# A change to a kernel

A Trainium2 kernel in raw Bass. Each change is traced through the code before it is run; then its result is given, and at the end why.

## The inputs

From the reference program:

~~~python
D_MODEL = 1024
BATCH = 1
SEQ = 256
DEPTH = 2
GRID_W = 64
CTX_LEN = 256
NA_HEAD_DIM = 64
NA_HEADS = (D_MODEL // 2) // NA_HEAD_DIM
NA_WIDTH = NA_HEADS * NA_HEAD_DIM
NA_KH = 8
NA_KW = 16
ML_HEAD_DIM = 128
ML_HEADS = (D_MODEL // 2) // ML_HEAD_DIM
ML_WIDTH = ML_HEADS * ML_HEAD_DIM
ML_CHUNK = 128
ML_GATE_CAP = 15.0
AB_IN_WIDTH = 3 * NA_WIDTH + 4 * ML_WIDTH + 4 * ML_HEADS
RW_HEAD_DIM = 64
RW_HEADS = D_MODEL // RW_HEAD_DIM
RW_DECAY_LORA = 64
RW_AAA_LORA = 64
RW_GATE_LORA = 160
RW_GN_EPS = 64e-5
D_FF = 4 * D_MODEL
ROPE_BASE = 10000.0
NORM_EPS = 1e-6
N_EVEN = (DEPTH + 1) // 2
N_ODD = DEPTH // 2
BLOCK = 128
D_FF_2 = 2816
EPS = 1e-6
SB_HEADS = 8
SB_HEAD_DIM = 64
SB_WIDTH = SB_HEADS * SB_HEAD_DIM
SG_GROUPS = 8
SG_GROUP_DIM = 64
SG_WIDTH = SG_GROUPS * SG_GROUP_DIM
SG_CHUNK = 128
EVEN_IN = 3 * SB_WIDTH + 2 * SG_WIDTH
EVEN_MIX = SB_WIDTH + SG_WIDTH
MLA_HEADS = 16
MLA_NOPE = 64
MLA_ROPE = 32
MLA_QK = MLA_NOPE + MLA_ROPE
MLA_V = 64
MLA_Q_LORA = 512
def setup_inputs(seed=0):
    out = dict(first_inputs(seed))
    for name, value in second_inputs(seed + 1).items():
        if name != "x":
            out[name + "_2"] = value
    return out
def setup_inputs(seed=0):
    import zlib
    import numpy as np
    out = dict(_drawn_inputs(seed))
    spreads = {}
    factors = {'na_q_norm': 8.0,
     'na_k_norm': 8.0,
     'na_rpb': 8.0,
     'ml_head_norm': 8.0,
     'rw_w1': 8.0,
     'rw_w2': 8.0,
     'rw_a0': 7.715,
     'rw_lnx_w': 6.427,
     'rw_lnx_b': 8.0,
     'ffn_pre_norm_2': 5.851,
     'mix_norm_2': 4.069,
     'sgu_ln_gain_2': 8.0,
     'sgu_ln_bias_2': 8.0,
     'mla_q_lora_gain_2': 8.0,
     'mla_kv_lora_gain_2': 8.0,
     'mla_q_gain_2': 8.0,
     'mla_k_gain_2': 8.0,
     'xmem_norm_2': 8.0,
     'xmem_mem_norm_2': 8.0,
     'xmem_q_gain_2': 8.0,
     'xmem_k_gain_2': 8.0,
     'ffn_post_norm_2': 7.003}
    for name, (base, spread) in spreads.items():
        noise = np.random.default_rng([zlib.crc32(name.encode()), seed]).standard_normal(out[name].shape)
        drawn = base * np.exp(spread * noise) if base else spread * noise
        out[name] = jnp.asarray(drawn.astype(out[name].dtype))
    for name, factor in factors.items():
        out[name] = (out[name] * factor).astype(out[name].dtype)
    return out
~~~

## The kernel

This version passes the check below. Parts that the changes do not touch are left out, as marked.

~~~python
from contextlib import ExitStack
import numpy as np
import concourse.bass as bass
from concourse import mybir
ALU = mybir.AluOpType
ACT = mybir.ActivationFunctionType
F32 = mybir.dt.float32
F32R = mybir.dt.float32r
I32 = mybir.dt.int32
AX = mybir.AxisListType
P = 128
T = 256
# ... lines 13 to 27 left out
    col, key = np.arange(P)[:, None] % GRID_W, np.arange(GRID_W)[None, :]
# ... lines 29 to 63 left out
    at, out = 0, {}
# ... lines 65 to 82 left out
    def wait_ge(self, sem, value):
        if self.passed.get(sem.name, 0) < value:
            self.eng.wait_ge(sem, value)
            self.passed[sem.name] = value
def bidir_dual_stack(nc, a, out, scratch_mod, scratch_rpb, noted):
    const_at, n_const = constant_columns()
    with ExitStack() as ctx:
# ... lines 90 to 96 left out
        def stage(side, name):
            stages[side.name] = name
# ... lines 99 to 103 left out
        def up(side, event=None):
            name = f"{stages[side.name]}_by_{side.name}"
            own[side.name] = (add(name, 1, event), count[name])
            return own[side.name][0], 1
        def landing(event):
            return add("landed_" + str(event).replace(" ", "_"), 16, ("dma", event))
        def latest(side):
            return own[side.name]
        def when(event):
            if noted is None:
                return sem("uncounted"), 1
            name, value = noted[event]
            return sem(name), value
        def also(event, same):
            now[event] = now[same]
        def bank(b, tile):
            last, tiles[b] = tiles.get(b), tile
            return (sem("setup_by_pe"), 0) if last is None else when(("read", last))
        x = sb("x", [P, 2, D])
        cx = sb("cx", [P, 2, D])
        sc = sb("sc", [P, 6, 512])
# ... lines 125 to 131 left out
        half = sb("half", [P, 64])
# ... lines 133 to 142 left out
        psum = ctx.enter_context(nc.psum_tensor("psum", [P, 8, 512], F32))
# ... lines 144 to 146 left out
        def area(at, *shape, rounded=False):
            n = int(np.prod(shape))
            v = (arena_parts if rounded else arena)[:, at:at + n]
            if len(shape) == 1:
                return v
            names = "abcde"[:len(shape)]
            return v.rearrange(f"p ({' '.join(names)}) -> p {' '.join(names)}",
                               **{k: s for k, s in zip(names[1:], shape[1:])})
# ... lines 155 to 166 left out
        def plan_ffn(name, gu, down):
            for n in range(0, D_FF2, 256):
                plan((name + "_gu", n // 256, 0), gu, KT, n, 256)
                plan((name + "_gu", n // 256, 0), gu, KT, D_FF2 + n, 256, at=256)
# ... lines 171 to 193 left out
                plan((w, 0, 0), a["rw_" + w][0, z], KT, 0, 64, at=64 * z)
        plan_rows("g1", a["rw_g1"][0], KT, 160)
        for i, w in enumerate("rkv"):
            plan_rows("rw_" + w, a["rw_w_rkv"][0, i], KT, D)
        plan_rows("rw_o", a["rw_w_o"][0], KT, D)
        plan_mlp("mlp1", 1)
        for layer in range(2):
            plan_ffn(f"pre{layer}", a["ffn_pre_w_gu_2"][layer], a["ffn_pre_w_down_2"][layer])
            if layer == 0:
                plan_rows("sbg_in", a["sbg_w_in_2"][0], KT, 2560)
                plan_rows("sbg_out", a["sbg_w_out_2"][0], KT, D)
            else:
                plan_rows("mla_in", a["mla_w_in_2"][0], KT, 800)
                plan_rows("mla_uq", a["mla_w_uq_2"][0], 4, 1536)
                plan_rows("mla_ukv", a["mla_w_ukv_2"][0], 2, 2048)
                plan_rows("mla_out", a["mla_w_out_2"][0], KT, D)
            plan_rows(f"xkv{layer}", a["xmem_wkv_2"][layer], KT, 2 * D)
            plan_rows(f"xq{layer}", a["xmem_wq_2"][layer], KT, D)
            plan_rows(f"xo{layer}", a["xmem_wo_2"][layer], KT, D)
            plan_ffn(f"post{layer}", a["ffn_post_w_gu_2"][layer], a["ffn_post_w_down_2"][layer])
        slab_at = {name: i for i, (name, _) in enumerate(slabs)}
        def slab(pe, name):
            i = slab_at[name]
# ... lines 217 to 222 stand in the diff
            return [(key + "_gu", n, 0) for n in range(11)] + [(key + "_down", n, k) for n in range(2) for k in range(3)]
        def mlp_slabs(name):
            return [(f"{name}_{kind}", n, g) for kind, n, g in MLP_ORDER]
        sbg_slabs = [("sbg_in", n, 0) for n in range(5)]
        def mem_slabs(layer):
            return [(f"xkv{layer}", n, 0) for n in range(4)] + [(f"xq{layer}", n, 0) for n in range(2)]
        for names in (mlp_slabs("mlp0"), mlp_slabs("mlp0c"), mlp_slabs("mlp1"), ffn_slabs("pre0"), sbg_slabs, mem_slabs(0), ffn_slabs("post0"),
                      ffn_slabs("pre1"), mem_slabs(1), ffn_slabs("post1")):
            for name in names:
                split_at[name] = len(split_at)
        split_names = list(split_at)
        AHEAD = {}
        for key, names, n in (("mlp0", mlp_slabs("mlp0"), 1), ("mlp0c", mlp_slabs("mlp0c"), 1),
                              ("mlp1", mlp_slabs("mlp1"), 1), ("pre0", ffn_slabs("pre0"), 1), ("sbg", sbg_slabs, 1),
                              ("mem0", mem_slabs(0), 1), ("post0", ffn_slabs("post0"), 1),
                              ("pre1", ffn_slabs("pre1"), 1), ("mem1", mem_slabs(1), 1),
                              ("post1", ffn_slabs("post1"), 1)):
            AHEAD[key] = names[0:n]
        def slab_rows(name):
            return sum(piece[0] for piece in slabs[slab_at[name]][1]) if name[0].endswith("_down") else KT
        def raw_view(name):
            return ring[:, slab_at[name] % RING, :].rearrange("p (k n) -> p k n", k=8)
        def low_view(name):
            return ring_parts[:, slab_at[name] % RING, :].rearrange("p (k n) -> p k n", k=8)
        def high_view(name):
            return highs[:, split_at[name] % 2]
        def high_act(act, name):
# ... lines 250 to 254 left out
            for h in range(2):
                k = slice(4 * h, min(4 * h + 4, rows))
                nc.scalar.copy(high_view(name)[:, k, :], raw_view(name)[:, k, :]).then_inc(*up(act, ("high", name, h)))
        def low_dve(dve, name, h):
            stage(dve, "split")
            k = slice(4 * h, min(4 * h + 4, slab_rows(name)))
            dve.wait_ge(*when(("high", name, h)))
            nc.vector.tensor_tensor(low_view(name)[:, k, :], raw_view(name)[:, k, :],
                                    high_view(name).bitcast(F32)[:, k, :], ALU.subtract)\
                .then_inc(*up(dve, ("low", name, h)))
# ... lines 265 to 267 left out
        def low_slabs(dve, names):
            for name in names:
                for h in range(2):
                    low_dve(dve, name, h)
        def parts(name):
            high, low = high_view(name), low_view(name)
            return ((high, 0), (high, 1), (low, 0))
        def rows3_pe(pe, name, lhs, kt, n_total, banks, tiles=(0, 1), needs=(), first=0, key=None):
# ... lines 276 to 278 left out
            for n in range(first, n_total // 512):
                for k0 in range(0, kt, 8):
                    w = (name, n, k0 // 8)
                    nk = min(8, kt - k0)
                    for t in range(2):
# ... lines 284 to 286 left out
                        for k in range(nk):
                            if key is not None:
                                pe.wait_ge(*when(("read", (key, k // 2))))
                            if k % 4 == 0:
                                pe.wait_ge(*when(("low", w, k // 4)))
                            for i, (s, q) in enumerate(parts(w)):
# ... lines 293 to 295 left out
                            ins.then_inc(*up(pe, (name, "full", n, tiles[t])))
                    if k0 + nk == kt:
                        ins.then_inc(*up(pe, (name, "full", n, tiles[1])))
                        also(("used", slab_at[w]), (name, "full", n, tiles[1]))
# ... lines 300 to 309 left out
        def norm_act(act, key, src, needs=()):
# ... lines 311 to 314 left out
            for t in range(2):
                nc.scalar.activation(sc[:, 4:6, :].rearrange("p a b -> p (a b)"), src[:, t, :], ACT.Square,
                                            accum_out=s[:, t:t + 1]).then_inc(*up(act, (key, "squares", t)))
                act.wait_ge(*latest(act))
        def norm_pool(pool, key):
# ... lines 320 to 324 left out
            nc.gpsimd.tensor_tensor(s[:, 4:6], s[:, 2:4], half[:, 0:2], ALU.pow).then_inc(*up(pool, (key, "rstd")))
            pool.wait_ge(*latest(pool))
        def norm_dve(dve, key, src, off, scale, shift=None, plus1=False, dest=None):
# ... lines 328 to 330 left out
            for t in range(2):
                xn = sc[:, 2 * t:2 * t + 2, :].rearrange("p a b -> p (a b)")
# ... lines 333 to 365 left out
        def norm_pe(pe, key):
            stage(pe, "norm")
            norm_stat(None, key)
            for b in range(4):
                pe.wait_ge(*bank(b + 4, (key, b)))
                for k in (2 * b, 2 * b + 1):
                    for t in range(2):
                        pe.wait_ge(*when((key, "normed", t)))
                        at = 256 * (k % 2) + 128 * t
                        ins = nc.tensor.transpose(psum[:, b + 4, at:at + 128],
                                                  sc[:, 2 * t + k // 4, 128 * (k % 4):128 * (k % 4) + 128], ident)
                ins.then_inc(*up(pe, (key, "turned", b)))
        first_rows = {"L0a": sc[:, 0:4, :].rearrange("p (t a) b -> p t (a b)", t=2), "C0a": area(0, 2, 1024)}
# ... lines 379 to 407 left out
        def first_out_act(act):
            stage(act, "norm")
            for b in range(4):
                act.wait_ge(*when(("C0a", "turned", b)))
                nc.scalar.copy(hT[:, 2 * b:2 * b + 2, 256:512],
# ... lines 413 to 428 left out
        def rows_pe(pe, name, lhs, tiles, kt, n_total, banks, needs=(), only=None, each=None):
# ... lines 430 to 433 left out
            for n in range(0, n_total, 512):
# ... lines 435 to 439 left out
                for k0 in range(0, kt, 8):
# ... lines 441 to 451 left out
                            ins.then_inc(*up(pe, (name, "full", n // 512, tile)))
                    if k0 + nk == kt:
                        ins.then_inc(*up(pe, (name, "full", n // 512, tiles[-1])))
                        also(("used", slab_at[(name, n // 512, k0 // 8)]), (name, "full", n // 512, tiles[-1]))
# ... lines 456 to 463 left out
        def setup_sp(sp):
# ... lines 465 to 467 left out
            nc.sync.dma_start(sc[0:ROWS_A["rows"], 0, 0:P], a["vec_a"])\
                .then_inc(landing("vec_a"), 16)
            nc.sync.dma_start(sc[0:ROWS_B["rows"], 1, 0:P], a["vec_b"])\
# ... lines 471 to 475 left out
        def setup_pool(pool):
# ... lines 477 to 487 left out
            nc.gpsimd.memset(half[:, :], -0.5).then_inc(*up(pool))
# ... lines 489 to 522 left out
        def setup_pe(pe):
            pe.wait_ge(*when(("dma", "const")))
            for i, (rows, ev) in enumerate(((ROWS_A, "vec_a"), (ROWS_B, "vec_b"))):
# ... lines 526 to 528 left out
                nc.tensor.transpose(psum[:, i, 0:n], sc[0:n, i, 0:P], ident[0:n, 0:n]).then_inc(*up(pe, ("vec", "turned", i)))
# ... lines 530 to 533 left out
                nc.vector.tensor_copy(col[:, 0:n], psum[:, i, 0:n]).then_inc(*up(dve, ("read", ("vec", i))))
                dve.wait_ge(*latest(dve))
        def setup_act(act):
            act.wait_ge(*when(("read", ("vec", 1))))
            act.wait_ge(*when("csil zero"))
            for i, name in enumerate(("c", "c_ctx")):
                nc.scalar.activation(csil[:, :, 22 + i], colB[:, ROWS_B[name]:ROWS_B[name] + 8], ACT.Silu).then_inc(*up(act, "silu c"))
# ... lines 541 to 543 left out
        def ada_matmuls(pe, part):
# ... lines 545 to 548 left out
            pe.wait_ge(*when("silu c"))
            pe.wait_ge(*when(("dma", f"ada_b {part}")))
            pe.wait_ge(*when(("dma", "const")))
            at = slice(base, base + 2 * ns)
# ... lines 553 to 570 left out
        def ada_rows_act(act, part):
# ... lines 572 to 574 left out
            nc.scalar.copy(adab[base:base + 2 * ns, :], psum[0:2 * ns, ADA_BANK[part], :])\
                .then_inc(*up(act, ("read", ("ada", part))))
            also(("ada", "rows", part), ("read", ("ada", part)))
        def ada_turn_pe(pe, part, b):
            stage(pe, "ada")
            layer, n0, ns, base = ADA_PARTS[part]
            at = slice(base, base + 2 * ns)
# ... lines 582 to 622 left out
        def ab_in_pe(pe):
# ... lines 624 to 632 left out
            also(("used", slab_at[("ab_in", 7, 0)]), ("gates", "full", 3))
        def ab_in_act(act):
            stage(act, "ab_in")
            for n, name in enumerate(AB):
                for t in range(4):
# ... lines 638 to 644 left out
                    elif name == "vb":
                        ins = nc.scalar.copy(vb[:, t, :, 0:128], src.rearrange("p (h d) -> p h d", h=4))
                    else:
                        ins = nc.scalar.copy({"qa": qa, "ka": ka, "va": va, "qb": qb}[name][:, t, :], src)
                    ins.then_inc(*up(act, event))
        def qk_norm_dve(dve):
            stage(dve, "qk")
            for i in range(8):
                y = (qa, ka)[i % 2][:, i // 2, :].rearrange("p (h d) -> p h d", h=8)
                sq = sc[:, i % 2, :].rearrange("p (h d) -> p h d", h=8)
# ... lines 655 to 678 left out
        def qk_norm_pool(pool):
            stage(pool, "qk")
            for i in range(8):
# ... lines 682 to 685 left out
                nc.gpsimd.tensor_tensor(r, r, half[:, 0:8], ALU.pow).then_inc(*up(pool, ("qk", "rstd", i)))
# ... lines 687 to 701 left out
        def att_pe(pe, key, units, needs=(), queue=None, each=0):
# ... lines 703 to 719 left out
            def values(i):
# ... lines 721 to 724 left out
                for j, (vs, part) in enumerate(u["v"]):
                    for k in range(nk):
                        v = vs(k)
                        w = v.shape[-1]
                        ins = nc.tensor.matmul(psum[part:part + w, 4 + i % 2, P * j:P * j + P], v,
                                               sc[:, 4 + i % 2, P * k:P * k + P], start=(k == 0), stop=(k == nk - 1))
# ... lines 731 to 735 left out
        def att_dve(dve, key, units, scale, probs=True, after_first=()):
            stage(dve, "att")
            def maximum(i):
                u = units[i]
                n, s, b = u["keys"], sc[:, i % 2, :], psum[:, i % 2, :]
# ... lines 741 to 768 left out
            def normalise(i):
# ... lines 770 to 777 left out
                nc.vector.tensor_scalar(sc2[:, i % 2, 0:n], sc[:, 2 + i % 2, 0:n], ri, None, ALU.mult).then_inc(*up(dve, (key, "probs", i)))
# ... lines 779 to 781 left out
        def att_act(act, key, units, scale, needs=()):
# ... lines 783 to 785 left out
            def exponent(i):
# ... lines 787 to 792 left out
                src = psum[:, i % 2, 0:n] if u["bias"] is None else sc[:, i % 2, 0:n]
                nc.scalar.activation(sc[:, 2 + i % 2, 0:n], src, ACT.Exp, bias=nm,
                                            scale=scale if u["bias"] is None else 1.0,
                                            accum_out=stat[:, 104 + i % 4:105 + i % 4]).then_inc(*up(act, (key, "exp", i)))
                if u["bias"] is None:
                    also(("read", (key, "s", i)), (key, "exp", i))
# ... lines 799 to 801 left out
        def att_probsT(act, key, units, i):
# ... lines 803 to 806 left out
            nc.scalar.copy(sc[:, 4 + i % 2, 0:n], psum[:, 2 + i % 2, 0:n]).then_inc(*up(act, (key, "probsT", i)))
            also(("read", (key, "t", i)), (key, "probsT", i))
        def att_out(act, key, units, i):
            u = units[i]
            act.wait_ge(*when((key, "out", i)))
            for j, ((vs, part), dst) in enumerate(zip(u["v"], u["dst"])):
                w = dst.shape[0]
                nc.scalar.copy(dst, psum[part:part + w, 4 + i % 2, P * j:P * j + P]).then_inc(*up(act, ("read", (key, "o", i)) if j == len(u["v"]) - 1 else None))
        def head_rows(h):
            return slice(64 * (h % 2), 64 * (h % 2) + 64)
# ... lines 817 to 852 left out
        mlW = sc[:, 0:2, :]
        mlK = sc[:, 2:4, :]
        mlX = sc[:, 4, :]
# ... lines 856 to 885 left out
        def decay_dve(dve):
# ... lines 887 to 892 left out
            for z in range(2):
                for t in range(4):
                    s = slice(P * t, P * t + P)
# ... lines 896 to 902 left out
            for j in range(4):
                for z in range(2):
                    t = ORDER[z][j]
                    s = slice(P * t, P * t + P)
# ... lines 907 to 921 left out
        def decay_act(act):
# ... lines 923 to 928 left out
            nc.scalar.activation(ge[0:4], ge[0:4], ACT.Exp, scale=-1.0).then_inc(*up(act, "gate rows"))
            act.wait_ge(*latest(act))
        def decay_pe(pe):
            stage(pe, "decay")
            pe.wait_ge(*when("gate rows"))
            pe.wait_ge(*bank(1, "gate columns"))
# ... lines 935 to 945 left out
            ins.then_inc(*up(pe, "gate columns full"))
        def decay_out_dve(dve):
            dve.wait_ge(*when("gate columns full"))
            nc.vector.tensor_copy(sc2[:, 2, 0:160], psum[:, 1, 0:160]).then_inc(*up(dve, ("read", "gate columns")))
# ... lines 950 to 987 left out
        def mlT_act(act):
            stage(act, "mlT")
            act.wait_ge(*when(("qk", "turned", 7)))
            for i in range(8):
                act.wait_ge(*when(("mlT", "full", i)))
                nc.scalar.copy((qbT, kbT)[i % 2][:, :, P * (i // 2):P * (i // 2) + P],
                                      psum[:, 4 + i % 4, :].rearrange("p (f t) -> p f t", f=4)).then_inc(*up(act, ("read", ("mlT", i))))
        def ml_pe(pe, queue):
# ... lines 996 to 999 left out
            for h in range(4):
# ... lines 1001 to 1009 left out
                for j in range(4):
                    for z in range(2):
# ... lines 1012 to 1014 left out
                        s = slice(P * t, P * t + P)
# ... lines 1016 to 1031 left out
        def ml_pool(pool):
            stage(pool, "ml")
            pool.wait_ge(*when("v ones"))
            pool.wait_ge(*when(("read", "gate columns")))
# ... lines 1036 to 1044 left out
        def ml_dve(dve):
            stage(dve, "ml")
            mask = (cst("st_fwd"), cst("st_bwd"))
            for h in range(4):
                for z in range(2):
# ... lines 1050 to 1053 left out
                    also(("read", ("ml", "M", h, z)), ("ml", "D", h, z))
# ... lines 1055 to 1067 left out
                also(("read", ("ml", "S", h)), ("ml", "W", h, 1))
# ... lines 1069 to 1081 left out
                        nc.vector.tensor_tensor(y, psum[:, b, 0:129], y, ALU.add).then_inc(*up(dve, ("read", ("ml", "P", i, z))))
# ... lines 1083 to 1099 left out
        def merge_dve(dve):
            stage(dve, "merge")
            for t in range(4):
                nc.vector.tensor_tensor(sc[:, t % 2, :].rearrange("p (h d) -> p h d", h=4), hs[:, t], hs[:, t],
                                               ALU.mult).then_inc(*up(dve))
                dve.wait_ge(*latest(dve))
                nc.vector.tensor_reduce(stat[:, 16 + 4 * t:20 + 4 * t],
                                               sc[:, t % 2, :].rearrange("p (h d) -> p h d", h=4), AX.X, ALU.add).then_inc(*up(dve, ("merge", "squares")))
# ... lines 1108 to 1122 left out
        def merge_pool(pool):
# ... lines 1124 to 1127 left out
            nc.gpsimd.tensor_tensor(stat[:, 16:32], stat[:, 16:32], half[:, 0:16], ALU.pow).then_inc(*up(pool, ("merge", "rstd")))
# ... lines 1129 to 1147 left out
                    nc.vector.tensor_tensor(tmp, psum[:, b, :], gates[t // 2][:, 512 * n:512 * n + 512], ALU.mult).then_inc(*up(dve, ("read", (name, n, t))))
# ... lines 1149 to 1151 left out
        hid_groups = [[area(4096 * g + 2048 * q, 8, 256, rounded=True) for q in range(2)] for g in range(2)]
        gates_m = (area(8192, 1024), area(9216, 1024))
        c_parts = [hT_parts[:, :, 256 * q:256 * q + 256] for q in range(2)]
        def mlp_pe(pe, name, src, tiles, key):
            stage(pe, "mlp")
            for kind, n, g in MLP_ORDER:
                w = (f"{name}_{kind}", n, g)
                if kind == "up":
                    for unit in (2 * n, 2 * n + 1):
                        b = unit % 4
                        pe.wait_ge(*bank(b, (name, unit)))
                        for j in range(2):
                            at = 256 * (unit % 2) + P * j
                            for k in range(KT):
                                pe.wait_ge(*when(("read", (key, k // 2))))
                                if k % 4 == 0:
                                    pe.wait_ge(*when(("low", w, k // 4)))
                                for i, (s, q) in enumerate(parts(w)):
# ... lines 1170 to 1173 left out
                    also(("used", slab_at[w]), (name, "full", 2 * n + 1))
                else:
                    pe.wait_ge(*when((name, "hidden", 4 * g + 3)))
                    for t in range(2):
# ... lines 1178 to 1180 left out
                        for k in range(8):
                            if k % 4 == 0:
                                pe.wait_ge(*when(("low", w, k // 4)))
                            for i, (s, q) in enumerate(parts(w)):
# ... lines 1185 to 1189 left out
                    if g == 3:
                        ins.then_inc(*up(pe, (name + "_down", "full", n, tiles[1])))
                        also(("used", slab_at[w]), (name + "_down", "full", n, tiles[1]))
                    else:
                        ins.then_inc(*up(pe, ("used", slab_at[w])))
        def mlp_act(act, name):
# ... lines 1196 to 1198 left out
            for m, (kind, n, g) in enumerate(MLP_ORDER):
                if kind == "up":
                    stage(act, "mlp")
                    for unit in (2 * n, 2 * n + 1):
                        act.wait_ge(*when((name, "full", unit)))
                        if unit >= 2:
                            act.wait_ge(*when((name, "hidden", unit - 2)))
                        nc.scalar.activation(sc[:, unit % 2, :], psum[:, unit % 4, :], ACT.Relu)\
# ... lines 1207 to 1209 left out
        def mlp_dve(dve, name, following=()):
            names = mlp_slabs(name)
            low_slabs(dve, names[len(AHEAD[name]):2])
            for m, (kind, n, g) in enumerate(MLP_ORDER):
                if kind == "up":
                    stage(dve, "mlp")
                    for unit in (2 * n, 2 * n + 1):
                        g_, at = unit // 4, 2 * (unit % 4)
                        t = sc[:, unit % 2, :]
                        high, low = [v[:, at:at + 2, :].rearrange("p a b -> p (a b)") for v in hid_groups[g_ % 2]]
# ... lines 1220 to 1225 left out
                        nc.vector.tensor_copy(high, t).then_inc(*up(dve))
                        dve.wait_ge(*latest(dve))
                        nc.vector.tensor_tensor(low, t, high.bitcast(F32), ALU.subtract)\
                            .then_inc(*up(dve, (name, "hidden", unit)))
                if m + 2 < len(names):
                    for h in range(2):
                        low_dve(dve, names[m + 2], h)
# ... lines 1233 to 1248 left out
        scf = sc[:, :, :].rearrange("p a b -> p (a b)")
# ... lines 1250 to 1286 left out
        HH = (slice(0, 64), slice(64, 128))
# ... lines 1288 to 1343 left out
        def proj_pe(pe):
            stage(pe, "proj")
            for i, m in enumerate(MIXES):
                pe.wait_ge(*when(("rw", "mixed", i)))
                x_, w = mixed[i % 2], mix_width(m)
                if m in "wag":
# ... lines 1350 to 1357 left out
                    also(("used", slab_at[name]), (name, "full", j))
                    also(("rw", "mix used", i), (name, "full", j))
# ... lines 1360 to 1373 left out
                elif m in "rk":
                    for n in range(2):
# ... lines 1376 to 1382 left out
                        also(("used", slab_at[("rw_" + m, n, 0)]), ("rw_" + m, "full", n, 3))
                    also(("rw", "mix used", i), ("rw_" + m, "full", 1, 3))
                else:
                    rows_pe(pe, "rw_v", lambda k, t: mixed[1][:, k, P * t:P * t + P], range(4), KT, D, [0, 1, 2, 3])
                    stage(pe, "proj")
                    also(("rw", "mix used", i), ("rw_v", "full", 1, 3))
        def proj_act(act):
            stage(act, "proj")
            for i, m in enumerate(MIXES):
# ... lines 1392 to 1397 left out
                elif m == "g":
                    name = ("g1", 0, 0)
                    for j, n in enumerate((128, 32)):
# ... lines 1401 to 1404 left out
                        also(("sig g", j), ("read", (name, j)))
                    for b in range(2, 6):
                        act.wait_ge(*when(("g2", "full", b)))
                        nc.scalar.copy(gT[:, 2 * b - 4:2 * b - 2, :].rearrange("p a b -> p (a b)"), psum[:, b, :]).then_inc(*up(act, ("read", ("g2", b))))
                elif m in "rk":
                    w = mix_width(m)
                    for n in range(2):
                        for j in range(4):
                            act.wait_ge(*when(("rw_" + m, "full", n, j)))
                            nc.scalar.copy({"r": rT, "k": kT}[m][:, 4 * n + j, :], psum[:, j, 0:w]).then_inc(*up(act, ("read", ("rw_" + m, n, j))))
                else:
                    act.wait_ge(*when(("rw", "mixed", 5)))
                    for n in range(2):
                        for t in range(4):
                            act.wait_ge(*when(("rw_v", "full", n, t)))
                            nc.scalar.copy(v_rows[:, t, 512 * n:512 * n + 512], psum[:, t, :]).then_inc(*up(act, ("read", ("rw_v", n, t))))
                            also(("rw_v", "rows", n, t), ("read", ("rw_v", n, t)))
# ... lines 1422 to 1457 left out
        def prep_pe(pe, f, tick):
# ... lines 1459 to 1466 left out
            c = slice(P * f, P * f + P)
            if tick in (-7, -5):
# ... lines 1469 to 1472 left out
                for t in (slice(0, 256), slice(256, 512)):
# ... lines 1474 to 1530 left out
        def prep_dve(dve, f, tick):
# ... lines 1532 to 1545 left out
            if tick == -1:
                dve.wait_ge(*when(("kk", "full", f)))
                nc.vector.tensor_scalar(sq, psum[:, 4, :], 1e-24, None, ALU.max).then_inc(*up(dve, ("kk bounded", f)))
                also(("read", ("kk", f)), ("kk bounded", f))
# ... lines 1550 to 1673 left out
        def inv_act(act, f, tick):
# ... lines 1675 to 1677 left out
            for i, z in inv_at(tick):
                if INV_STEPS[i][4] is None:
                    act.wait_ge(*when(("inv", "full", f, i, z)))
                    nc.scalar.copy(B[INV_STEPS[i][3]][z], chunks(psum[:, AT[("inv", i, z)], :]))\
# ... lines 1682 to 1707 left out
        def gram_pe(pe, f, tick):
            stage(pe, "gram")
            for f, z, c in gram_at(f, tick):
                b = AT[("gram", z, c)]
                s = slice(64 * c, 64 * c + 64)
# ... lines 1713 to 1784 left out
        def walk_act(act, f, hop):
# ... lines 1786 to 1789 left out
            for z in range(2):
                if part == 0:
                    act.wait_ge(*when(("W", "full", f, i, z)))
                    nc.scalar.copy(Wt[z], walk_tile(z, 0)).then_inc(*up(act, ("W", "out", f, i, z)))
                    also(("read", ("W", f, i, z)), ("W", "out", f, i, z))
                if part == 1:
# ... lines 1796 to 1799 left out
                    nc.scalar.copy(Ut[z], walk_tile(z, 1)).then_inc(*up(act, ("U", "out", f, i, z)))
                    also(("read", ("U", f, i, z)), ("U", "out", f, i, z))
# ... lines 1802 to 1811 left out
        def walk_dve(dve, f, hop):
# ... lines 1813 to 1816 left out
            for z in range(2):
# ... lines 1818 to 1826 left out
                also(("read", ("S psum", f, i, z)), ("S", f, i + 1, z))
        def walk_y(dve, f, i):
# ... lines 1829 to 1841 left out
            if i == 7:
                also(("chains", f), ("read", ("Y", f, 7, 1)))
# ... lines 1844 to 1880 left out
        def readout_dve(dve):
# ... lines 1882 to 1903 left out
            for f in range(8):
                dve.wait_ge(*when(("y turned", f)))
                t = sc[:, f % 2, 0:256]
# ... lines 1907 to 1909 left out
                nc.vector.tensor_tensor(t, t, psum[:, f % 4, 256:512], ALU.add).then_inc(*up(dve, ("read", ("y", f))))
# ... lines 1911 to 1913 left out
        def readout_pool(pool):
# ... lines 1915 to 1918 left out
            nc.gpsimd.tensor_tensor(ystat, ystat, half[:, 0:32], ALU.pow).then_inc(*up(pool, "y rstd"))
            pool.wait_ge(*latest(pool))
            gate_load(pool, "gate r", gates_r[0], 1, 0, 2)
        def readout_pe(pe):
            stage(pe, "readout")
            pe.wait_ge(*when("y normed"))
            for f in range(8):
                pe.wait_ge(*bank(f % 4, ("y", f)))
                for h in HH:
                    for c in range(4):
                        s = slice(64 * c, 64 * c + 64)
# ... lines 1930 to 1932 left out
                                               cst("eye64")[h, :], start=True, stop=True)
                ins.then_inc(*up(pe, ("y turned", f)))
        def gain(name, layer=0, n=8):
            at = ROWS_B[name] + n * layer
            return colB[:, at:at + n]
        def add_rows_dve(dve, name, banks, scale, split=()):
            stage(dve, "add")
            for n in range(2):
                for i in range(2):
                    dve.wait_ge(*when((name, "full", n, i)))
                    b = rows_bank(name, n, i, range(2), banks)
                    dst = x[:, i, 512 * n:512 * n + 512]
                    nc.vector.scalar_tensor_tensor(dst, psum[:, b, :], scale, dst, ALU.mult, ALU.add).then_inc(*up(dve, (name, "added", n, i)))
                    also(("read", (name, n, i)), (name, "added", n, i))
                if n == 0:
                    for slab_name in split:
                        for h in range(2):
                            low_dve(dve, slab_name, h)
                    stage(dve, "add")
            dve.wait_ge(*latest(dve))
        UP_BANKS = [4, 5, 6, 7]
        hid_parts = [area(at, 22, 256, rounded=True) for at in (0, 5632)]
        def swiglu_pe(pe, key):
# ... lines 1956 to 1974 stand in the diff
        def swiglu_act(act, key):
            names = ffn_slabs(key)
            for name in names[len(AHEAD[key]):2]:
# ... lines 1978 to 1988 stand in the diff
        def swiglu_dve(dve, key, following=()):
            names = ffn_slabs(key)
# ... lines 1991 to 2008 stand in the diff
            stage(dve, "swiglu")
            add_rows_dve(dve, key + "_down", UP_BANKS, 0.5, names[15:] + list(following))
        eq = area(0, 4, 256)
        ek = area(1024, 4, 256)
        ev = area(2048, 2, 512)
        eu = area(3072, 2, 512)
        eg = area(4096, 2, 512)
        e_gain, e_bias = area(6144, 512), area(6656, 512)
        ew = area(7168, 8, P)
        ewT = area(8192, 8, P)
        esq = area(9216, 2, 512)
        def even_pool(pool):
            stage(pool, "even")
            pool.wait_ge(*when(("pre0_down", "added", 1, 1)))
            nc.gpsimd.dma_start(e_gain, a["sgu_ln_gain_2"][0].partition_broadcast(P))\
                .then_inc(landing("ln gain"), 16)
            nc.gpsimd.dma_start(e_bias, a["sgu_ln_bias_2"][0].partition_broadcast(P))\
                .then_inc(landing("ln bias"), 16)
            nc.gpsimd.dma_start(ew, a["sgu_w_2"][0].rearrange("g t s -> t g s"))\
                .then_inc(landing("sgu w"), 16)
        def even_pool_rstd(pool):
            stage(pool, "even")
            pool.wait_ge(*when("g squares"))
            nc.gpsimd.tensor_scalar(stat[:, 132:134], stat[:, 132:134], 1.0 / 512, EPS, ALU.mult, ALU.add).then_inc(*up(pool))
            pool.wait_ge(*latest(pool))
            nc.gpsimd.tensor_tensor(stat[:, 132:134], stat[:, 132:134], half[:, 0:2], ALU.pow).then_inc(*up(pool, "g rstd"))
            pool.wait_ge(*latest(pool))
        def even_in_pe(pe):
            stage(pe, "even")
            for n in range(2):
                w = ("sbg_in", n, 0)
                for j in range(4):
                    pe.wait_ge(*bank(j, ("sbg", n, j)))
                    for k in range(KT):
                        pe.wait_ge(*when(("read", ("mix0", k // 2))))
                        if k % 4 == 0:
                            pe.wait_ge(*when(("low", w, k // 4)))
                        for i, (s, q) in enumerate(parts(w)):
                            ins = nc.tensor.matmul(psum[:, j, 0:256], s[:, k, P * j:P * j + P], x_parts[q][:, k, :],
                                                   start=(k == 0 and i == 0), stop=(k == 7 and i == 2))
                    ins.then_inc(*up(pe, ("sbg", "full", n, j)))
                also(("used", slab_at[("sbg_in", n, 0)]), ("sbg", "full", n, 3))
            rows3_pe(pe, "sbg_in", x_parts, KT, 2560, [4, 5, 6, 7], first=2)
# ... lines 2052 to 2058 left out
        def even_in_act(act):
            act.wait_ge(*when(("pre0_down", "full", 1, 1)))
            high_act(act, sbg_slabs[1])
            for n in range(2):
                stage(act, "even")
                for j in range(4):
                    act.wait_ge(*when(("sbg", "full", n, j)))
                    nc.scalar.copy((eq, ek)[n][:, j, :], psum[:, j, 0:256]).then_inc(*up(act, ("read", ("sbg", n, j))))
# ... lines 2067 to 2075 left out
        def even_gate_dve(dve):
# ... lines 2077 to 2107 left out
            for t in range(2):
                dve.wait_ge(*when(("mixed", "full", t)))
                for g in range(8):
                    c = slice(64 * g, 64 * g + 64)
# ... lines 2112 to 2114 left out
                also(("read", ("mixed", t)), ("gated", t))
# ... lines 2116 to 2119 left out
        def even_gate_pe(pe):
# ... lines 2121 to 2123 left out
            for t in range(2):
                pe.wait_ge(*bank(2 + t, ("mixed", t)))
                for g in range(8):
                    c = slice(64 * g, 64 * g + 64)
# ... lines 2128 to 2142 left out
        def stick_act(act):
            stage(act, "stick")
            act.wait_ge(*when(("sbg_in", "full", 4, 1)))
            def softplus(i):
                n, s = sb_units[i]["keys"], sc[:, i % 2, :]
# ... lines 2148 to 2150 left out
                nc.scalar.activation(s[:, 0:n], sc[:, 2 + i % 2, 0:n], ACT.Abs).then_inc(*up(act))
# ... lines 2152 to 2156 left out
            def weights(i):
# ... lines 2158 to 2161 left out
                nc.scalar.activation(sc2[:, i % 2, 0:n], sc[:, i % 2, 0:n], ACT.Exp).then_inc(*up(act, ("sb", "probs", i)))
# ... lines 2163 to 2165 left out
        def stick_dve(dve):
            stage(dve, "stick")
            def scaled(i):
                n, r = sb_units[i]["keys"], sc[:, 2 + i % 2, :]
# ... lines 2170 to 2172 left out
                also(("read", ("sb", "s", i)), ("sb", "z", i))
            def exponent(i):
                n, s, r = sb_units[i]["keys"], sc[:, i % 2, :], sc[:, 2 + i % 2, :]
                d = slice(n - P, n)
# ... lines 2177 to 2206 left out
        def rstd_pool(pool, v, width, before, event):
# ... lines 2208 to 2210 left out
            nc.gpsimd.tensor_tensor(v, v, half[:, 0:v.shape[1]], ALU.pow).then_inc(*up(pool, event))
# ... lines 2212 to 2279 left out
        def mla_act(act):
            stage(act, "mla")
            act.wait_ge(*when(("pre1_down", "full", 1, 1)))
            for n in range(2):
                for t in range(2):
                    act.wait_ge(*when(("mla_in", "full", n, t)))
                    w = 512 if n == 0 else 288
                    nc.scalar.copy((cq, ckv)[n][:, t, :], psum[:, 2 * n + t, 0:w]).then_inc(*up(act, ("read", ("mla_in", n, t))))
            for n in range(3):
                for t in range(2):
                    act.wait_ge(*when(("mla_uq", "full", n, t)))
                    nc.scalar.copy(mq[:, t].rearrange("p h d -> p (h d)")[:, 512 * n:512 * n + 512],
                                          psum[:, (2 * n + t) % 4, :]).then_inc(*up(act, ("read", ("mla_uq", n, t))))
            for n in range(4):
                for t in range(2):
                    act.wait_ge(*when(("mla_ukv", "full", n, t)))
                    nc.scalar.copy(mkv[:, t].rearrange("p h d -> p (h d)")[:, 512 * n:512 * n + 512],
                                          psum[:, 4 + (2 * n + t) % 4, :]).then_inc(*up(act, ("read", ("mla_ukv", n, t))))
            for i, (y, t, g) in enumerate(mla_turns):
                act.wait_ge(*when(("mlaT", "full", i)))
                nc.scalar.copy((mqT, mkT)[y][0:96, 4 * g:4 * g + 4, P * t:P * t + P],
# ... lines 2301 to 2386 left out
        mem_parts = [area(at, 8, 256, rounded=True) for at in (6144, 8192)]
# ... lines 2388 to 2393 left out
        def xmem_pe(pe, l):
            rows3_pe(pe, f"xkv{l}", mem_parts, KT, 2 * D, [0, 1, 2, 3], tiles=(2, 3), key=f"xm{l}")
            rows3_pe(pe, f"xq{l}", x_parts, KT, D, [4, 5, 6, 7], key=f"xx{l}")
# ... lines 2397 to 2406 left out
        def xmem_act(act, l):
# ... lines 2408 to 2410 left out
            for n in range(4):
                stage(act, "xmem")
                for i, t in enumerate((2, 3)):
                    act.wait_ge(*when((f"xkv{l}", "full", n, t)))
                    b = (2 * n + i) % 4
                    nc.scalar.copy(xkm[:, i, n, :], psum[:, b, 0:256]).then_inc(*up(act))
                    nc.scalar.copy(xvm[:, i, n, :], psum[:, b, 256:512]).then_inc(*up(act, ("read", (f"xkv{l}", n, t))))
                high_act(act, names[n + 2])
            stage(act, "xmem")
            for n in range(2):
                for t in range(2):
                    act.wait_ge(*when((f"xq{l}", "full", n, t)))
                    nc.scalar.copy(xqr[:, t, 2 * n:2 * n + 2, :].rearrange("p a b -> p (a b)"),
# ... lines 2424 to 2448 left out
                    nc.vector.tensor_scalar(dst, src, colB[:, at:at + 1], None, ALU.mult).then_inc(*up(dve, ("read", (f"xT{l}", i))))
# ... lines 2450 to 2488 left out
        def _(eng):
# ... lines 2490 to 2516 left out
            mlp_pe(pe, "mlp0", x_parts, (0, 1), "L0m")
# ... lines 2518 to 2528 left out
            mlp_pe(pe, "mlp1", x_parts, (0, 1), "L1m")
# ... lines 2530 to 2624 left out
        def _(eng):
# ... lines 2626 to 2642 left out
            gated_rows_dve(dve, "ab_out", range(4), [0, 1, 2, 3], gates_a, ("gate a0", "gate a1"))
            norm_dve(dve, "L0m", x, 0, mcol(0, 0, 4), mcol(0, 0, 3), True, dest=x_parts)
# ... lines 2645 to 2647 left out
            gated_rows_dve(dve, "mlp0_down", (0, 1), UP_BANKS, gates_m, ("gate m0", "gate m1"))
# ... lines 2649 to 2659 left out
            gated_rows_dve(dve, "rw_o", range(2), [4, 5, 6, 7], gates_r, ("gate r",))
            norm_dve(dve, "L1m", x, 0, mcol(1, 0, 4), mcol(1, 0, 3), True, dest=x_parts)
            mlp_dve(dve, "mlp1", AHEAD["pre0"])
            gated_rows_dve(dve, "mlp1_down", range(2), [4, 5, 6, 7], gates_m, ("gate n",))
            norm_dve(dve, "pre0", x, 0, gain("ffn_pre", 0), dest=x_parts)
            swiglu_dve(dve, "pre0", AHEAD["sbg"])
            norm_dve(dve, "mix0", x, 0, gain("mix", 0), dest=x_parts)
# ... lines 2667 to 2671 left out
            norm_dve(dve, "xx0", x, 0, gain("xmem", 0), dest=x_parts)
# ... lines 2673 to 2676 left out
            norm_dve(dve, "post0", x, 0, gain("ffn_post", 0), dest=x_parts)
            swiglu_dve(dve, "post0", AHEAD["pre1"])
            norm_dve(dve, "pre1", x, 0, gain("ffn_pre", 1), dest=x_parts)
# ... lines 2680 to 2687 left out
            norm_dve(dve, "xx1", x, 0, gain("xmem", 1), dest=x_parts)
# ... lines 2689 to 2692 left out
            norm_dve(dve, "post1", x, 0, gain("ffn_post", 1), dest=x_parts)
            swiglu_dve(dve, "post1")
        @block.gpsimd
        def _(eng):
# ... lines 2697 to 2711 left out
            gate_load(pool, "gate a0", gates_a[0], 0, 0, 2)
            gate_load(pool, "gate a1", gates_a[1], 0, 1, 2)
            pool.wait_ge(*when(("merge", "turned", 3)))
            gate_load(pool, "gate m0", gates_m[0], 0, 0, 5)
            gate_load(pool, "gate m1", gates_m[1], 0, 1, 5)
# ... lines 2717 to 2726 left out
            gate_load(pool, "gate n", gates_m[0], 1, 0, 5)
# ... lines 2728 to 2774 left out
~~~

## The check

Each version is built for the chip and then run in the instruction-level simulator with its race detector on. The run must end, and the outputs must be finite and agree with the reference within bounds. A version can fail by a data race, a semaphore race, a deadlock, NaN or inf, wrong values, a read of memory that it has not written, or a refusal by the build. The simulator fills memory that was never written with NaN and refuses most reads of bytes that still belong to an earlier tile.

## Change 1, to the kernel above

~~~diff
--- before.py
+++ after.py
@@ -217,6 +217,7 @@
             pe.wait_ge(*when(("slab", i)))
             return ring[:, i % RING, :].rearrange("p (k n) -> p k n", k=8)
         x_parts = [area(at, 8, 256, rounded=True) for at in (11264, 13312)]
+        x_both = area(11264, 2, 8, 256, rounded=True)
         split_at = {}
         highs = area(15360, 2, 8, 512, rounded=True)
         def ffn_slabs(key):
@@ -1956,19 +1957,20 @@
             stage(pe, "swiglu")
             for n in range(11):
                 w = (key + "_gu", n, 0)
+                high, low = high_view(w), low_view(w)
                 for part in range(2):
-                    b = 2 * (n % 2) + part
-                    pe.wait_ge(*bank(b, (key, "gu", n, part)))
                     for j in range(2):
-                        at = 256 * part + P * j
+                        b = 4 * (n % 2) + 2 * part + j
+                        pe.wait_ge(*bank(b, (key, "gu", n, part)))
+                        c = slice(256 * part + P * j, 256 * part + P * j + P)
                         for k in range(KT):
                             pe.wait_ge(*when(("read", (key, k // 2))))
                             if k % 4 == 0:
                                 pe.wait_ge(*when(("low", w, k // 4)))
-                            for i, (s, q) in enumerate(parts(w)):
-                                ins = nc.tensor.matmul(psum[:, b, 256 * j:256 * j + 256], s[:, k, at:at + P],
-                                                       x_parts[q][:, k, :], start=(k == 0 and i == 0),
-                                                       stop=(k == 7 and i == 2))
+                            nc.tensor.matmul(psum[:, b, :], high[:, k, c], x_both[:, :, k, :],
+                                             start=(k == 0), stop=False)
+                            ins = nc.tensor.matmul(psum[:, b, 0:256], low[:, k, c], x_parts[0][:, k, :],
+                                                   start=False, stop=(k == 7))
                     ins.then_inc(*up(pe, (key, "gu full", n, part)))
                 also(("used", slab_at[w]), (key, "gu full", n, 1))
             rows3_pe(pe, key + "_down", hid_parts, 22, D, UP_BANKS, needs=[(key, "hidden", 10)])
@@ -1978,11 +1980,8 @@
                 high_act(act, name)
             for n in range(11):
                 stage(act, "swiglu")
-                act.wait_ge(*when((key, "gu full", n, 0)))
-                if n >= 2:
-                    act.wait_ge(*when((key, "hidden", n - 2)))
-                nc.scalar.activation(sc[:, n % 2, :], psum[:, 2 * (n % 2), :], ACT.Silu)\
-                    .then_inc(*up(act, ("read", (key, "gu", n, 0))))
+                act.wait_ge(*when((key, "gate", n)))
+                nc.scalar.activation(sc[:, n % 2, :], sc[:, n % 2, :], ACT.Silu).then_inc(*up(act, (key, "silu", n)))
                 high_act(act, names[n + 2])
             for name in names[13:]:
                 high_act(act, name)
@@ -1991,18 +1990,26 @@
             low_slabs(dve, names[len(AHEAD[key]):2])
             for n in range(11):
                 stage(dve, "swiglu")
-                dve.wait_ge(*when(("read", (key, "gu", n, 0))))
-                dve.wait_ge(*when((key, "gu full", n, 1)))
-                t = sc[:, n % 2, :]
+                t, u = sc[:, n % 2, :], sc[:, 2 + n % 2, :]
+                for part, v in enumerate((t, u)):
+                    dve.wait_ge(*when((key, "gu full", n, part)))
+                    y = psum[:, 4 * (n % 2) + 2 * part:4 * (n % 2) + 2 * part + 2, :]
+                    nc.vector.tensor_copy(v.rearrange("p (j c) -> p j c", j=2), y[:, :, 256:512]).then_inc(*up(dve))
+                    dve.wait_ge(*latest(dve))
+                    nc.vector.tensor_tensor(v.rearrange("p (j c) -> p j c", j=2), y[:, :, 0:256],
+                                            v.rearrange("p (j c) -> p j c", j=2), ALU.add)\
+                        .then_inc(*up(dve, (key, "up" if part else "gate", n)))
+                    also(("read", (key, "gu", n, part)), (key, "up" if part else "gate", n))
+                    low_dve(dve, names[n + 2], part)
+                    stage(dve, "swiglu")
+                dve.wait_ge(*when((key, "silu", n)))
                 high, low = [v[:, 2 * n:2 * n + 2, :].rearrange("p a b -> p (a b)") for v in hid_parts]
-                nc.vector.tensor_tensor(t, t, psum[:, 2 * (n % 2) + 1, :], ALU.mult)\
-                    .then_inc(*up(dve, ("read", (key, "gu", n, 1))))
+                nc.vector.tensor_tensor(t, t, u, ALU.mult).then_inc(*up(dve))
                 dve.wait_ge(*latest(dve))
                 nc.vector.tensor_copy(high, t).then_inc(*up(dve))
                 dve.wait_ge(*latest(dve))
                 nc.vector.tensor_tensor(low, t, high.bitcast(F32), ALU.subtract).then_inc(*up(dve, (key, "hidden", n)))
-                for h in range(2):
-                    low_dve(dve, names[n + 2], h)
+                dve.wait_ge(*latest(dve))
             for name in names[13:15]:
                 for h in range(2):
                     low_dve(dve, name, h)
~~~

### Trace

1. Hunks, in order.
 - Hunk 1 adds `x_both = area(11264, 2, 8, 256, rounded=True)`, a view over the arena columns of `x_parts`.
 - Hunk 2 (`swiglu_pe`) gives each (part, j) its own bank, `b = 4 * (n % 2) + 2 * part + j`, and replaces three 256-column products per k by one 512-column and one 256-column product.
 - Hunk 3 (`swiglu_act`) makes Silu work in place on `sc[:, n % 2, :]`, waits for event "gate" and signals "silu". The waits on "gu full" part 0 and "hidden" n-2 go.
 - Hunk 4 (`swiglu_dve`) evacuates both parts into `sc[:, n % 2, :]` and `sc[:, 2 + n % 2, :]`, moves `low_dve(names[n + 2], part)` between them, multiplies `t` by `u`, and ends the trip with a wait on `latest`.

2. Is `x_both` the same bytes? It holds 2*8*256 = 4096 columns from 11264 to 15360. Index q=0 starts at 11264 and q=1 at 13312, which are the starts of both `x_parts`. `highs` begins at 15360, so nothing new is covered. Its writer is `norm_dve(..., dest=x_parts)`, and PE still waits on `("read", (key, k // 2))` for every k.

3. Is the new product legal and equal? `x_both[:, :, k, :]` has 2*256 = 512 moving columns, and `psum[:, b, :]` has 512 fp32 words, exactly one bank. The printed lines do not show whether the builder wants the ranks to match; the element counts agree. Columns 0:256 collect high*x_high and, through the second matmul, low*x_high. Columns 256:512 collect high*x_low. Their sum is the three products that `parts(w)` named.

4. Do the accumulation flags hold? At k=0 the high matmul has `start=True` and covers all 512 columns. The low matmul with `start=False` then adds on columns just written. Each bank holds one group, so no second start clears it. `stop` appears only on the low matmul at k=7; the Trainium skill's PSUM page states that the last flag has no observable effect on hardware. The values are sound.

5. Banks by trip: n=0 uses 0,1 (part 0) and 2,3 (part 1); n=1 uses 4,5,6,7; n=2 returns to 0..3; n=10 ends on 0..3. `bank(b, (key, "gu", n, part))` runs once per bank and yields the read of the previous tile. For n=1 that is the norm tile `(key, b)` on banks 4..7. For n=2 it is `("read", (key, "gu", 0, part))`, set by `also(("read", (key, "gu", n, part)), ...)` on the DVE add that reads the bank last. The preceding copy is complete by then, because `dve.wait_ge(*latest(dve))` sits between. The down projection on 4..7 meets tiles of n=9, which have that event too. The bank side closes.

6. Does "gu full" cover both j banks? The increment stands after the j loop, on the last low matmul of j=1, k=7. Matmuls complete in program order, so both banks are complete. DVE reads `y` over two banks of this part while PE writes only other banks. Each DVE instruction has one PSUM input, as it must.

7. Could the moved `low_dve` deadlock? Trip n, part 0: DVE signals "gate", then waits for `("high", names[n+2], 0)`. ACT waits on "gate" n, runs Silu, then `high_act(names[n+2])`. Lines 250 to 254 are left out; the high buffer is shared with `names[n]` by parity, so a dependence on its use, "gu full" n part 1, is likely. PE reaches that using lows of `names[n]` (before the loop for n=0 and n=1, else made in trip n-2) and bank reads of trip n-2. Nothing there depends on DVE trip n. At n=10 the name is index 12 of 17, a down slab, in bounds. There is no cycle in the printed lines.

8. Does the lost ACT wait on "hidden" n-2 matter? The first writer of `sc[:, n % 2, :]` is now DVE. Its reads in trip n-2 end before `dve.wait_ge(*latest(dve))` at the trip's end, and ACT follows through "gate". For n=0 the earlier readers of `sc[:, 0:4]` are the norm transposes on PE, which precede "gu full" 0 in PE order. `norm_act` uses only `sc[:, 4:6]`. This is covered.

9. Now the data of the multiply, `nc.vector.tensor_tensor(t, t, u, ALU.mult)`. The input `t` is written by ACT, and `dve.wait_ge(*when((key, "silu", n)))` covers it. What covers `u`? Its writer is the DVE add of part 1, which increments with event "up" n.
 - After that add, the printed DVE stream is: `low_dve(names[n+2], 1)`, which waits on `("high", name, 1)` and subtracts; then the wait on "silu" n; then the multiply.
 - No line waits for "up" n on DVE, and `latest` is not waited on between the add and the multiply.

10. Can another wait imply "up" n? "silu" n follows "gate" n, which DVE signalled before it even copied part 1. `("high", names[n+2], 1)` follows Silu on ACT and at most PE's "gu full" n part 1; neither comes after the DVE add. PE's wait on `("read", (key, "gu", n, 1))` belongs to trip n+2. So no semaphore path leads from the write of `u` to its read, in trip 0, trip 5 or trip 10.

11. Does being on one engine supply the order? The Trainium skill's VectorE page warns that the drain does not make a same-engine read-after-write safe, and that an intervening operation removed the stale read on the chip. Here the subtract intervenes, so the measured value on silicon would probably be right. A race detector asks for an ordering rather than a likely delay. The code around shows that convention: copy then add on `v`, multiply then copy into `high`, copy then subtract each have `dve.wait_ge(*latest(dve))` between them. The read of `u` is the one pair without it.

12. Lines 265 to 267, right after `low_dve`'s printed increment, are left out; a trailing wait on `latest` there would order `u`. The printed part of `low_dve` has none, and its results are handed to PE by event, so none is needed for its own purpose.

13. The remaining tail closes: `t`, `high` and `low` are chained by waits, and "hidden" 10 still gates the down projection.

14. Weighing: bank reuse, accumulation and the cycle through ACT all close. The one unclosed place is the read of `u` in the first trip, after an add with no wait on it. Values would stay finite and probably right, so the expected failure is a reported race on `sc[:, 2 + n % 2, :]` between two DVE instructions at trip 0 of "pre0". The left-out lines of `low_dve` are the main reason it might pass instead.

Verdict before the run: it fails with a data race (chance of passing: 42 in 100).

### Result

The version failed with a data race.

~~~text
RaceCondition: Single-core race (core 0)
READ(sc) without proper synchronization with prior op WRITE(sc) which is DVE instruction #1779, but this READ is only synchronized with DVE instructions through #1778.
Prior Instruction I-24859 : DVE TensorTensor wait:S[swiglu_by_dve]>=3 out=[dt.float32@sc_set+1024:[[3072, 128], [1, 512]]] in=[dt.float32@psum_set+1024:[[4096, 128], [512, 2], [1, 256]], dt.float32@sc_set+1024:[[3072, 128], [1, 512]]] op=AluOpType.add  update:S[swiglu_by_dve]++1
Current Instruction I-24863 : DVE TensorTensor wait:S[swiglu_by_act]>=1 out=[dt.float32@sc_set:[[3072, 128], [1, 512]]] in=[dt.float32@sc_set:[[3072, 128], [1, 512]], dt.float32@sc_set+1024:[[3072, 128], [1, 512]]] op=AluOpType.mult  update:S[swiglu_by_dve]++1
~~~

## Trying a fix

Step 9 found this fault. The unsynchronised read is the multiply I-24863, whose second input at sc_set+1024 is `u` of an even trip; the write is the part 1 add, DVE #1779. The multiply waits for S[swiglu_by_act]>=1 and is ordered only through #1778. A DVE wait on "up" n is owed.

~~~diff
--- before.py
+++ after.py
@@ -2003,4 +2003,5 @@
                     low_dve(dve, names[n + 2], part)
                     stage(dve, "swiglu")
+                dve.wait_ge(*when((key, "up", n)))
                 dve.wait_ge(*when((key, "silu", n)))
                 high, low = [v[:, 2 * n:2 * n + 2, :].rearrange("p a b -> p (a b)") for v in hid_parts]
~~~

The add of part 1 signals "up" n earlier in the same DVE stream, so the new wait orders `u` before the multiply and cannot block by itself. It stands after the second `low_dve`, leaving the moved subtracts in place. Trips, banks and tile sizes stay as they are. What remains is a second fault behind the first, such as a left-out reader of `sc[:, 2:4, :]`, or numerical bounds; steps 5 to 8 make both unlikely. Chance of passing: 85 in 100.

The patched version passed the check.

The patch cures the fault: the passing run confirms that a DVE wait on "up" n before the multiply orders `u`, and that no second fault stood behind it in the check; the patched version was not run on a chip. It gives up no part of the change. A wait on `latest` straight after the part 1 add would also do, but ahead of the second `low_dve`. "steps 5 to 8 make both unlikely": the values rest on steps 3 and 4.

## Why change 1 failed

The rule comes from the message: program order on DVE is not accepted as synchronization, so the reader of a tile needs a wait or an explicit drain that orders it after the write: the wait on the writer's own increment, on that of a later compute instruction of the same stream, or on an event that itself follows the write. Before the change, `t` was multiplied by PSUM under the wait on "gu full" part 1, and there was no DVE-written `u`.

On a chip the old value is likely safe. The Trainium skill's VectorE page measured that one intervening DVE operation removed the stale read, and the subtract intervenes. This pair was not run.

The trace in hindsight. The forecast was right. Steps 9 and 10 decided it and hold.

Step 12 left a doubt over the unprinted lines after `low_dve`'s increment; the result settles that nothing there orders `u`. Step 7 rested on a guess about the unprinted lines of `high_act`; the patched version keeps the moved `low_dve` where the change put it and passed, so the move makes no deadlock. The same pass bears out steps 3 to 6 and 8 as far as the check reaches. Step 11's expectation of right values on silicon was not run.

To carry over. When a change makes a VectorE instruction read what an earlier one of the same stream wrote, as when an operand moves from PSUM into an SBUF tile, check that an explicit drain stands between them or that the reader waits on that write's increment or that of a later compute instruction of the stream; a wait on another engine's event counts only if that event is ordered after the write.
